# A change to a kernel

A Trainium2 kernel in Tile. Each change is traced through the code before it is run; then its result is given, and at the end why.

## The inputs

From the reference program:

~~~python
D_MODEL = 1024
BATCH = 1
SEQ = 512
DEPTH = 1
M_HEADS = 4
M_V_DIM = 128
M_QK_DIM = 64
M_CHUNK = 64
A_HEADS = 8
A_HEAD_DIM = 64
WINDOWS = (128, 512, 2048)
DILATIONS = (1, 4, 16)
ROT_DIM = A_HEAD_DIM // 4
ROPE_THETA = 500000.0
MIX_WIDTH = M_HEADS * M_V_DIM + A_HEADS * A_HEAD_DIM
IN_SPLITS = (M_HEADS * M_QK_DIM, M_HEADS * M_QK_DIM, M_HEADS * M_V_DIM, M_HEADS * M_V_DIM,
             4 * M_HEADS, A_HEADS * A_HEAD_DIM, A_HEADS * A_HEAD_DIM, A_HEADS * A_HEAD_DIM)
IN_COLS = sum(IN_SPLITS)
D_FF = 2816
N_MOD = 9
HALF_STEP = 0.5
EPS = 1e-6
NEG_INF = -1e30
kernel_name = 'hybrid_mlstm_dilated_attn_macaron_adaln'
_drawn_inputs = setup_inputs
def setup_inputs(seed: int = 0) -> dict:
    key = jax.random.key(seed)
    ks = jax.random.split(key, 20)
    f32 = jnp.float32
    def nrm(k, shape, scale):
        return jax.random.normal(k, shape, f32) * scale
    gate_bias = (nrm(ks[9], (DEPTH, 4, M_HEADS), 0.1)
                 + jnp.array([0.0, 1.0, 0.0, 1.0], f32)[None, :, None]
                 * jnp.linspace(3.0, 6.0, M_HEADS, dtype=f32)[None, None, :])
    return {
        'x': nrm(ks[0], (BATCH, SEQ, D_MODEL), 1.0),
        'c': nrm(ks[1], (BATCH, D_MODEL), 1.0),
        'w_ada': nrm(ks[2], (DEPTH, D_MODEL, N_MOD * D_MODEL), 0.5 * D_MODEL ** -0.5),
        'b_ada': nrm(ks[3], (DEPTH, N_MOD * D_MODEL), 0.02),
        'g_ffn1': 1.0 + nrm(ks[4], (DEPTH, D_MODEL), 0.02),
        'w_gu1': nrm(ks[5], (DEPTH, D_MODEL, 2 * D_FF), D_MODEL ** -0.5),
        'w_down1': nrm(ks[6], (DEPTH, D_FF, D_MODEL), D_FF ** -0.5),
        'g_mix': 1.0 + nrm(ks[7], (DEPTH, D_MODEL), 0.02),
        'w_in': nrm(ks[8], (DEPTH, D_MODEL, IN_COLS), D_MODEL ** -0.5),
        'gate_bias': gate_bias,
        'g_q': 1.0 + nrm(ks[10], (DEPTH, A_HEAD_DIM), 0.02),
        'g_k': 1.0 + nrm(ks[11], (DEPTH, A_HEAD_DIM), 0.02),
        'g_mh': 1.0 + nrm(ks[12], (DEPTH, M_HEADS * M_V_DIM), 0.02),
        'w_out': nrm(ks[13], (DEPTH, MIX_WIDTH, D_MODEL), MIX_WIDTH ** -0.5),
        'g_ffn2': 1.0 + nrm(ks[14], (DEPTH, D_MODEL), 0.02),
        'w_gu2': nrm(ks[15], (DEPTH, D_MODEL, 2 * D_FF), D_MODEL ** -0.5),
        'w_down2': nrm(ks[16], (DEPTH, D_FF, D_MODEL), D_FF ** -0.5),
        'g_final': 1.0 + nrm(ks[17], (DEPTH, D_MODEL), 0.02),
    }
def setup_inputs(seed=0):
    import zlib
    import numpy as np
    out = dict(_drawn_inputs(seed))
    spreads = {}
    factors = {'b_ada': 2.734,
     'g_ffn1': 8.0,
     'g_mix': 8.0,
     'g_q': 8.0,
     'g_k': 8.0,
     'g_mh': 64.0,
     'g_ffn2': 23.037,
     'g_final': 8.246}
    for name, (base, spread) in spreads.items():
        noise = np.random.default_rng([zlib.crc32(name.encode()), seed]).standard_normal(out[name].shape)
        drawn = base * np.exp(spread * noise) if base else spread * noise
        out[name] = __import__('jax').numpy.asarray(drawn.astype(out[name].dtype))
    for name, factor in factors.items():
        out[name] = (out[name] * factor).astype(out[name].dtype)
    return out
~~~

## The kernel

This version passes the check below. Parts that the changes do not touch are left out, as marked.

~~~python
import math
from contextlib import ExitStack
import concourse.bass as bass
from concourse import mybir
from concourse._compat import with_exitstack
from concourse.masks import make_identity
F32 = mybir.dt.float32
F32R = mybir.dt.float32r
BF16 = mybir.dt.bfloat16
AF = mybir.ActivationFunctionType
ALU = mybir.AluOpType
AX = mybir.AxisListType
P = 128
S = 512
D = 1024
KT = D // P
# ... lines 17 to 23 stand in the diff
AH = 8
HD = 64
EPS = 1e-6
BIG = 1e30
GROWS = 100
# ... lines 29 to 34 stand in the diff
    PSUM = bass.MemoryType.PSUM
# ... lines 36 to 44 stand in the diff
    nc.sync.dma_start(csb, t["c"].partition_broadcast(P))
    xt = []
    for k in range(KT):
        xk = act.tile([P, S], F32, tag="x", bufs=KT, name=f"x{k}")
        nc.sync.dma_start(xk, t["xT"][k])
        xt.append(xk)
    vecs = const.tile([P, t["vecs"].shape[1]], F32, name="vecs")
    nc.scalar.dma_start(vecs, t["vecs"])
    bada = vecs[:, 0:72]
    g_ffn1, g_mix, g_ffn2, g_final = (vecs[:, 72 + 8 * i:80 + 8 * i] for i in range(4))
# ... lines 55 to 57 left out
    ident = const.tile([P, P], F32, name="ident")
    make_identity(nc, ident)
    ones = const.tile([P, P], F32, name="ones")
    nc.vector.memset(ones, 1.0)
    epsc = const.tile([P, 1], F32, name="epsc")
# ... lines 63 to 65 left out
    def ada(j):
        w = wpool.tile([P, D], F32, tag="raw", bufs=5, name="w_ada")
        nc.sync.dma_start(w, t["w_ada"][j])
        junk = ep.tile([P, D], BF16, tag="junk", bufs=1, name="junk")
        nc.vector.scalar_tensor_tensor(junk, w, 1.0, csb, op0=ALU.mult, op1=ALU.mult,
                                       accum_out=mods[:, j:j + 1])
    def split_load(src, cols, raw_dma=None):
        raw = wpool.tile([P, 1024], F32, tag="raw", bufs=5, name="raw")
        (raw_dma or nc.sync).dma_start(raw[:, :cols], src)
        hi = wpool.tile([P, 1024], F32R, tag="hi", bufs=3, name="hi")
        nc.scalar.activation(hi[:, :cols], raw[:, :cols], AF.Copy)
        lo = wpool.tile([P, 1024], F32R, tag="lo", bufs=3, name="lo")
        nc.vector.tensor_sub(lo[:, :cols], raw[:, :cols], hi[:, :cols].bitcast(F32))
        return hi, lo
    def mm3(o, lh, ll, rh, rl, start, stop):
# ... lines 81 to 120 stand in the diff
            nc.vector.scalar_tensor_tensor(co[:, 0, k0:k1], mods[:, j_sc * 8 + k0:j_sc * 8 + k1], 1.0,
                                           bada[:, j_sc * 8 + k0:j_sc * 8 + k1], op0=ALU.add, op1=ALU.add)
            nc.vector.tensor_mul(co[:, 0, k0:k1], co[:, 0, k0:k1], g[:, k0:k1])
            nc.vector.tensor_add(co[:, 1, k0:k1], mods[:, j_sh * 8 + k0:j_sh * 8 + k1],
                                 bada[:, j_sh * 8 + k0:j_sh * 8 + k1])
    coef_tiles = {j: const.tile([P, 2, KT], F32, name=f"coef{j}") for j in (1, 4, 7)}
    gate_tiles = {j: const.tile([P, KT], F32, name=f"gate{j}") for j in (2, 5, 8)}
    def gate_coef(j, half):
        g = gate_tiles[j]
# ... lines 130 to 148 stand in the diff
                sg = fp.tile([P, S], F32, tag="sg", bufs=2, name="sg")
                nc.scalar.activation(sg, pg, AF.Silu)
                af = fp.tile([P, S], F32, tag="af", bufs=2, name="af")
                nc.vector.tensor_mul(af, sg, pu)
                h = fp.tile([P, S], F32R, tag="ah", bufs=HALF + 1, name="ah")
                nc.scalar.activation(h, af, AF.Copy)
                lo = fp.tile([P, S], F32R, tag="al", bufs=HALF + 1, name="al")
# ... lines 156 to 176 stand in the diff
                            k = 4 * q + kk
                            for i, o in enumerate((pg, pu)):
                                c = slice(kk * 256 + i * P, kk * 256 + (i + 1) * P)
                                mm3(o, hi[:, c], lo[:, c], *hs[k], k == 0, k == KT - 1)
                    swiglu(pg, pu)
                    fill(slot)
# ... lines 183 to 192 stand in the diff
                            c = slice((k - a) * P, (k - a + 1) * P)
                            mm3(o, hi[:, c], lo[:, c], ah[k], al[k], k == f0, k == f1 - 1)
                    nc.vector.scalar_tensor_tensor(xt[m], o, gate_tiles[j_gt][:, m:m + 1], xt[m],
                                                   op0=ALU.mult, op1=ALU.add)
                    if half == 1:
# ... lines 198 to 211 stand in the diff
        fill1.setdefault(4 + i * (slots - 4) // len(rest), []).append(j)
# ... lines 213 to 223 stand in the diff
        nc.scalar.dma_start(cst, t["rope"])
        nmask = mx.tile([P, 896], F32, name="nmask")
# ... lines 226 to 239 stand in the diff
        nc.vector.memset(gcol[64:80, :], 1.0)
        nc.vector.tensor_scalar(gcol[:, 0:1], gcol[:, 0:1], -(HD ** -0.5), None, op0=ALU.mult)
        rtab = mx.tile([P, 2, 2, NT, 16], F32, name="rtab")
        for i in range(2):
            g = grow[:, 16 * i:16 * i + 16]
            gb = g[:, None, :].to_broadcast([P, NT, 16])
            nc.gpsimd.tensor_mul(rtab[:, i, 0], cst[:, :, 0:16], gb)
            for a in range(2):
# ... lines 248 to 273 stand in the diff
                    ts = slice(i * P, (i + 1) * P)
                    for kk in range(2):
                        k = 2 * c + kk
                        w = slice(kk * 512, kk * 512 + 512)
# ... lines 278 to 299 stand in the diff
                nc.scalar.activation(sq, src[a], AF.Square)
                nc.vector.tensor_reduce(ssq[:, 0, a * AH:(a + 1) * AH],
                                        sq.rearrange("p (h d) -> p h d", d=HD), axis=AX.X, op=ALU.add)
            nc.vector.tensor_scalar(ssq[:, 1], ssq[:, 0], 1.0 / HD, EPS, op0=ALU.mult, op1=ALU.add)
            nc.scalar.activation(ssq[:, 2], ssq[:, 1], AF.Sqrt)
            nc.vector.reciprocal(ssq[:, 2], ssq[:, 2])
            newton(ssq[:, 2], ssq[:, 1], ssq[:, 3])
            xn = mx.tile([P, NT * MH * (DV + 1)], F32, tag="xn", bufs=1, name="xn")
            xn = xn[:, :NT * AH * HD].rearrange("p (a h d) -> p a h d", a=NT, h=AH)
# ... lines 309 to 315 stand in the diff
                    ss = rtab[:, i, 1, a, 8 * b:8 * b + 8][:, None, :].to_broadcast([P, AH, 8])
                    nc.gpsimd.tensor_mul(rot[:, 1, :, 8 * b:8 * b + 8], xn[:, a, :, 8 - 8 * b:16 - 8 * b], ss)
# ... lines 318 to 339 stand in the diff
        nc.vector.memset(gg, 0.0)
        lfb = mx.tile([P, 1], F32, name="lfb")
        nc.vector.tensor_copy(lfb[:GR], gbias[64:GROWS])
        zf = gps[64:GROWS]
        nc.vector.tensor_scalar(lf, zf, gbias[64:GROWS], None, op0=ALU.add)
        nc.scalar.activation(li, gps[0:GR], AF.Identity, bias=gbias[0:GR])
        nc.scalar.activation(gtmp, lf, AF.Abs)
        nc.scalar.activation(gtmp, gtmp, AF.Exp, scale=-1.0)
        nc.scalar.activation(gtmp, gtmp, AF.Ln, bias=1.0)
# ... lines 349 to 357 left out
        for d in range(2):
            r = slice(32 * d, 32 * d + 4)
            nc.vector.tensor_tensor_scan(along(gg, r, d), along(aa, r, d), along(aa, r, d), -3e38,
                                         op0=ALU.max, op1=ALU.max)
        nc.vector.tensor_add(m_, ff, gg)
        gst = mx.tile([P, S], F32R, name="gst")
        nc.vector.memset(gst.bitcast(F32), 0.0)
        nc.vector.tensor_copy(gst[0:GR], gg)
# ... lines 366 to 372 stand in the diff
            if i == 0:
# ... lines 374 to 380 stand in the diff
        def head_pair():
# ... lines 382 to 407 stand in the diff
                    o = 384 - a * P
                    nc.vector.tensor_tensor_reduce(pr, sc, nmask[:, o:o + S], 1.0, 3e38, ALU.add, ALU.min,
                                                   rd[:, 0, j, a:a + 1])
                    prob.append(pr)
                den = mx.tile([P, NT], F32, tag="den", bufs=2, name="den")
                for a in range(NT):
                    nc.scalar.activation(prob[a], prob[a], AF.Exp, bias=rd[:, 0, j, a:a + 1], scale=-1.0,
                                         accum_out=den[:, a:a + 1])
# ... lines 416 to 422 stand in the diff
                    if b % 2:
                        nc.vector.tensor_copy(pT, pt)
                    else:
                        nc.scalar.activation(pT, pt, AF.Copy)
                    pts.append(pT)
                h = 2 * p + j
                for a in range(NT):
                    for b in range(NT):
                        nc.tensor.matmul(ops[:, j, a], pts[b][:, a * P:(a + 1) * P],
                                         va[:, b, h * HD:(h + 1) * HD], start=b == 0, stop=b == NT - 1)
            osb = act.tile([P, S], F32, tag="hf", bufs=2, name="osb")
# ... lines 434 to 454 stand in the diff
        for a in range(NT):
            nc.any.tensor_copy(mv[:, a, :, 0:DV], vps[a].rearrange("p (h d) -> p h d", d=DV))
        hsum = [act.tile([P, S], F32, tag="hl", bufs=KT, name="hsum").rearrange("p (h d) -> p h d", h=MH)
                for _ in range(NT)]
        hss = mx.tile([P, 4, NT * MH], F32, name="hss")
        def part(e, d, b):
            if d == 0:
                return e[b][:, b * P:], b
            return e[b + 1][:, :(b + 1) * P], 0
        for h in range(MH):
# ... lines 465 to 488 stand in the diff
                    w, t0 = part(e, d, b)
# ... lines 490 to 496 stand in the diff
                        w, t0 = part(e, d, b)
                        o = (a - t0) * P
                        nc.tensor.matmul(num[:, 256 * d:256 * d + DV + 1], w[:, o:o + P], mv[:, b, h],
# ... lines 500 to 524 stand in the diff
                nc.tensor.transpose(pt[:, a * P:(a + 1) * P], hsum[a][:, h], ident)
            hf = act.tile([P, S], F32, tag="hf", bufs=2, name="hf")
            nc.vector.scalar_tensor_tensor(hf, pt, g_mh[:, h:h + 1], sig[h], op0=ALU.mult, op1=ALU.mult)
            hh, hl = head_pair()
            nc.scalar.activation(hh, hf, AF.Copy)
            nc.vector.tensor_sub(hl, hf, hh.bitcast(F32))
# ... lines 531 to 543 stand in the diff
    a = {}
    f = lambda v: np.ascontiguousarray(v)
    a["xT"] = f(np.asarray(x)[0].T.reshape(KT, P, S))
    a["c"] = f(np.asarray(c))
    a["w_ada"] = f(np.asarray(w_ada)[0].T.reshape(72, P, D))
    def cols(v):
        return np.asarray(v)[0].reshape(-1, P).T
    gb = np.zeros((P, 1), np.float32)
    gate_bias = np.asarray(gate_bias)[0]
    for row, kind in ((0, 0), (32, 2), (64, 1), (96, 3)):
        gb[row:row + MH, 0] = gate_bias[kind]
    gq, gk = np.asarray(g_q)[0], np.asarray(g_k)[0]
    two = np.stack([np.concatenate([gq, gq]), np.concatenate([gk, gk])], axis=1)
    a["vecs"] = f(np.concatenate([cols(b_ada), cols(g_ffn1), cols(g_mix), cols(g_ffn2), cols(g_final),
                                  cols(g_mh), gb, two], axis=1))
# ... lines 559 to 573 stand in the diff
        wg[:, :, row:row + MH] = g[:, :, kind].transpose(1, 0, 2)
    a["w_gate"] = f(wg.reshape(P, KT * GROWS))
    a["w_out"] = f(np.asarray(w_out)[0].reshape(2, 4, P, 4, 2, P).transpose(0, 3, 2, 4, 1, 5)
                   .reshape(2, 4, P, 1024))
# ... lines 578 to 584 stand in the diff
    inv = np.float32(500000.0) ** (np.float32(-2.0) * np.arange(half, dtype=np.float32) / np.float32(16))
    ang = (np.arange(S, dtype=np.float32)[:, None] * inv.astype(np.float32)[None, :]).astype(np.float32)
    cos, sin = np.cos(ang).astype(np.float32), np.sin(ang).astype(np.float32)
    rope = np.concatenate([cos, cos, -sin, sin], axis=1)
    a["rope"] = np.ascontiguousarray(rope.reshape(NT, P, 32).transpose(1, 0, 2))
    delta = np.abs(np.arange(896)[None, :] - 384 - np.arange(P)[:, None])
    count = np.zeros(delta.shape, np.int64)
# ... lines 592 to 606 stand in the diff
    import concourse.tile as _tile
    import numpy as _np
    from concourse.bass_utils import run_bass_kernel_spmd as _run
    nc = _bacc.Bacc("TRN2", target_bir_lowering=False, num_devices=1)
    arrays, aps = {}, {}
    for name, a in _layout(**{k: _np.asarray(v) for k, v in inputs.items()}).items():
# ... lines 613 to 621 left out
~~~

## The check

Each version is built for the chip and then run in the instruction-level simulator with its race detector on. The run must end, and the outputs must be finite and agree with the reference within bounds. A version can fail by a data race, a semaphore race, a deadlock, NaN or inf, wrong values, a read of memory that it has not written, or a refusal by the build. The simulator fills memory that was never written with NaN and refuses most reads of bytes that still belong to an earlier tile. Tile gives a tile its slot at its first write; tiles of one tag take their slots in the order in which the code first writes them, while other ready work may be reordered; a deadlock over slots is found when the kernel is built. The race detector takes semaphore waits and drains, with what follows from them, as order. Queue order serves between TensorE's matmuls and transposes, except in the row-tile case below; on another engine it does not order a compute instruction's write after an earlier compute instruction's read, whatever the distance. It also counts as data races, when nothing orders them, two engines on one PSUM bank and 32-partition quadrant, reads included; two matmuls from different row tiles of one tiling mode into one bank and quadrant; and two Pool instructions in which different Q7 cores both read or both write the same 16 partitions, the cores being counted from each operand's start partition. A wait on an engine's compute instruction covers its earlier compute instructions. Most reads of SBUF or PSUM bytes last written under another tensor's name are refused, padding included.

## Change 1, to the kernel above

~~~diff
--- before.py
+++ after.py
@@ -17,7 +17,7 @@
 NT = S // P
 DFF = 2816
 NF = DFF // P
-NFIRST = 3
+NFIRST = (3, 2)
 MH = 4
 DK = 64
 DV = 128
@@ -29,6 +29,7 @@
 GR = 36
 DOWN_CHUNKS = (((0, 6), (6, 11)), ((11, 17), (17, 22)))
 HALF = NF // 2
+LAST_CHUNKS = ((11, 15), (15, 19), (19, 22))
 @with_exitstack
 def layer(ctx: ExitStack, tc, t: dict, out):
     nc = tc.nc
@@ -36,9 +37,15 @@
     const = ctx.enter_context(tc.tile_pool(name="const", bufs=1))
     wpool = ctx.enter_context(tc.tile_pool(name="wpool", bufs=1))
     act = ctx.enter_context(tc.tile_pool(name="act", bufs=1))
-    psum = ctx.enter_context(tc.tile_pool(name="psum", bufs=8, space=PSUM))
-    def ps():
-        return psum.tile([P, S], F32, tag="ps", name="ps")
+    psum = ctx.enter_context(tc.tile_pool(name="psum", bufs=4, space=PSUM))
+    def ps(tag):
+        return psum.tile([P, S], F32, tag=f"ps{tag}", name="ps")
+    warm = const.tile([P, S], BF16, name="warm")
+    nc.vector.memset(warm, 0.0)
+    for _ in range(10):
+        nc.tensor.matmul(ps(1), warm[:, :P], warm, start=True, stop=True)
+    def open_bank(o):
+        nc.tensor.matmul(o, warm[:, :o.shape[0]], warm[:, :o.shape[1]], start=True, stop=False)
     early = ExitStack()
     ep = early.enter_context(tc.tile_pool(name="early", bufs=1))
     csb = ep.tile([P, D], F32, name="csb")
@@ -81,40 +88,41 @@
         nc.tensor.matmul(o, lh, rh, start=start, stop=False)
         nc.tensor.matmul(o, ll, rh, start=False, stop=False)
         nc.tensor.matmul(o, lh, rl, start=False, stop=stop)
-    sq_state = {}
-    def norm_add(key, k, xk):
-        sq = act.tile([P, S], F32, tag="sq", bufs=2, name="sq")
-        nc.scalar.activation(sq, xk, AF.Square)
+    WHOLE = slice(0, S)
+    HALVES = (slice(0, S // 2), slice(S // 2, S))
+    norms = {}
+    def norm_add(key, k, xk, cols=WHOLE):
+        n = norms.setdefault(key, {})
+        if k == 0:
+            n["acc"] = act.tile([P, S], F32, tag="sqacc", bufs=1, name="sqacc")
+        sq = n["acc"] if k == 0 else act.tile([P, S], F32, tag="sq", bufs=2, name="sq")
         if k == KT - 1:
-            sq_state[key]["last"] = sq
-        elif k == 0:
-            acc = act.tile([P, S], F32, tag="sqacc", bufs=1, name="sqacc")
-            nc.vector.tensor_copy(acc, sq)
-            sq_state[key] = {"acc": acc}
-        else:
-            acc = sq_state[key]["acc"]
-            nc.vector.tensor_add(acc, acc, sq)
-    def norm_rstd(key):
-        st = sq_state.pop(key)
-        sums = []
-        for src in (st["acc"], st["last"]):
-            pss = ps()
-            for i in range(NT):
-                nc.tensor.matmul(pss[:, i:i + 1], src[:, i * P:(i + 1) * P], ones[:, 0:1],
-                                 start=True, stop=True)
-            sums.append(pss)
-        small = act.tile([P, 5, NT], F32, tag="rs", bufs=2, name="rs")
-        nc.vector.tensor_scalar(small[:, 0], sums[0][:, :NT], 1.0 / D, EPS, op0=ALU.mult, op1=ALU.add)
-        nc.vector.scalar_tensor_tensor(small[:, 1], sums[1][:, :NT], 1.0 / D, small[:, 0],
-                                       op0=ALU.mult, op1=ALU.add)
-        nc.scalar.activation(small[:, 2], small[:, 1], AF.Sqrt)
-        nc.vector.reciprocal(small[:, 3], small[:, 2])
-        diag = act.tile([P, NT, P], F32, tag="diag", bufs=1, name="diag")
-        for i in range(NT):
-            nc.vector.tensor_scalar(diag[:, i], ident, small[:, 3, i:i + 1], None, op0=ALU.mult)
-        rb = ps()
-        nc.tensor.matmul(rb, ones, diag.rearrange("p a b -> p (a b)"), start=True, stop=True)
+            n[cols.start] = sq
+        nc.scalar.activation(sq[:, cols], xk[:, cols], AF.Square)
+        if 0 < k < KT - 1:
+            nc.vector.tensor_add(n["acc"][:, cols], n["acc"][:, cols], sq[:, cols])
+    def norm_rstd(key, cols, tag):
+        st = norms[key]
+        blocks = range(cols.start // P, cols.stop // P)
+        nb = len(blocks)
+        sums = ps(tag)[:, :nb]
+        open_bank(sums)
+        for last, src in enumerate((st["acc"], st[cols.start])):
+            for i, blk in enumerate(blocks):
+                nc.tensor.matmul(sums[:, i:i + 1], src[:, blk * P:(blk + 1) * P], ones[:, 0:1],
+                                 start=False, stop=bool(last) and i == nb - 1)
+        small = act.tile([P, 2, NT], F32, tag="rs", bufs=2, name="rs")
+        nc.scalar.activation(small[:, 0, :nb], sums, AF.Sqrt, bias=epsc, scale=1.0 / D)
+        nc.vector.reciprocal(small[:, 1, :nb], small[:, 0, :nb])
+        diag = act.tile([P, NT * P], F32, tag="tn", bufs=2, name="diag")[:, cols]
+        for i in range(nb):
+            nc.vector.tensor_scalar(diag[:, i * P:(i + 1) * P], ident, small[:, 1, i:i + 1], None, op0=ALU.mult)
+        rb = ps(tag)[:, :nb * P]
+        nc.tensor.matmul(rb, ones, diag, start=True, stop=True)
         return rb
+    dummy = const.tile([P, 1], F32, name="dummy")
+    def preload(func):
+        nc.scalar.activation(dummy, epsc, func)
     def coefs(g, j_sh, j_sc, ks):
         co = coef_tiles[j_sc]
         for k0, k1 in ks:
@@ -130,19 +138,41 @@
         nc.vector.tensor_add(g, mods[:, j * 8:j * 8 + 8], bada[:, j * 8:j * 8 + 8])
         if half:
             nc.vector.tensor_scalar(g, g, 0.5, None, op0=ALU.mult)
-    def modulated(k, rb, j_sc):
+    def modulated(k, j_sc, parts, into=None, hf_on_act=False):
         co = coef_tiles[j_sc]
-        tn = act.tile([P, S], F32, tag="tn", bufs=2, name="tn")
-        nc.vector.tensor_mul(tn, xt[k], rb)
-        hh = act.tile([P, S], F32R, tag="hh", bufs=KT, name="hh")
-        nc.scalar.activation(hh, tn, AF.Identity, bias=co[:, 1, k:k + 1], scale=co[:, 0, k:k + 1])
-        hf = act.tile([P, S], F32, tag="hf", bufs=2, name="hf")
-        nc.vector.tensor_scalar(hf, tn, co[:, 0, k:k + 1], co[:, 1, k:k + 1], op0=ALU.mult, op1=ALU.add)
-        hl = act.tile([P, S], F32R, tag="hl", bufs=KT, name="hl")
-        nc.vector.tensor_sub(hl, hf, hh.bitcast(F32))
+        sc, sh = co[:, 0, k:k + 1], co[:, 1, k:k + 1]
+        if into is None:
+            into = (act.tile([P, S], F32R, tag="hh", bufs=KT, name="hh"),
+                    act.tile([P, S], F32R, tag="hl", bufs=KT, name="hl"))
+        hh, hl = into
+        for c, rb in parts:
+            tn = act.tile([P, S], F32, tag="tn", bufs=2, name="tn")
+            nc.vector.tensor_mul(tn[:, c], xt[k][:, c], rb)
+            nc.scalar.activation(hh[:, c], tn[:, c], AF.Identity, bias=sh, scale=sc)
+            hf = act.tile([P, S], F32, tag="hf", bufs=2, name="hf")
+            if hf_on_act:
+                nc.scalar.activation(hf[:, c], tn[:, c], AF.Identity, bias=sh, scale=sc)
+            else:
+                nc.vector.tensor_scalar(hf[:, c], tn[:, c], sc, sh, op0=ALU.mult, op1=ALU.add)
+            nc.vector.tensor_sub(hl[:, c], hf[:, c], hh[:, c].bitcast(F32))
         return hh, hl
-    def ffn(n, rb, j_sc, j_gt, before_k, fill, norm_key):
+    def by_halves(key, j_sc, n_first, block):
+        hs = [None] * KT
+        rb = act.tile([P, S], F32, tag="rbs", bufs=1, name="rbs")
+        for cols in HALVES:
+            half = norm_rstd(key, cols, 1)
+            for k in range(n_first):
+                hs[k] = modulated(k, j_sc, [(cols, half)], hs[k])
+                block(k, hs[k], cols)
+            nc.scalar.activation(rb[:, cols], half, AF.Copy)
+        for k in range(n_first, KT):
+            hs[k] = modulated(k, j_sc, [(WHOLE, rb)])
+            block(k, hs[k], WHOLE)
+        return hs
+    def ffn(n, first, fill, j_sc, j_gt, norm_key):
         wa, wb, wd = t[f"w_guA{n}"], t[f"w_guB{n}"], t[f"w_down{n}"]
+        nf = NFIRST[n - 1]
+        per = 1024 // (256 * nf)
         with tc.tile_pool(name=f"ffn{n}", bufs=1) as fp:
             ah, al = [], []
             def swiglu(pg, pu):
@@ -156,21 +186,26 @@
                 nc.vector.tensor_sub(lo, af, h.bitcast(F32))
                 ah.append(h)
                 al.append(lo)
-            hs = []
-            acc = [ps() for _ in range(2 * NFIRST)]
-            for k in range(KT):
-                before_k(k)
-                hs.append(modulated(k, rb, j_sc))
-                hi, lo = split_load(wa[k], 256 * NFIRST)
-                for i in range(2 * NFIRST):
-                    c = slice(i * P, (i + 1) * P)
-                    mm3(acc[i], hi[:, c], lo[:, c], *hs[k], k == 0, k == KT - 1)
-            for i in range(NFIRST):
+            acc = [ps(i // 4) for i in range(2 * nf)]
+            if n == 2:
+                for o in acc:
+                    open_bank(o)
+            wts = {}
+            def block(k, h, cols):
+                if k % per == 0 and k // per not in wts:
+                    wts[k // per] = split_load(wa[k // per], 256 * nf * per)
+                hi, lo = wts[k // per]
+                for i in range(2 * nf):
+                    c = slice((k % per) * 256 * nf + i * P, (k % per) * 256 * nf + (i + 1) * P)
+                    mm3(acc[i][:, cols], hi[:, c], lo[:, c], h[0][:, cols], h[1][:, cols],
+                        n == 1 and k == 0, k == KT - 1)
+            hs = first(block)
+            for i in range(nf):
                 swiglu(acc[2 * i], acc[2 * i + 1])
             slot = 0
             for half in range(2):
-                for f in range(0 if half == 0 else HALF - NFIRST, HALF - NFIRST if half == 0 else NF - NFIRST):
-                    pg, pu = ps(), ps()
+                for f in range(0 if half == 0 else HALF - nf, HALF - nf if half == 0 else NF - nf):
+                    pg, pu = ps((f + 1) % 2), ps((f + 1) % 2)
                     for q in range(2):
                         hi, lo = split_load(wb[f, q], 1024)
                         for kk in range(4):
@@ -183,10 +218,9 @@
                     slot += 1
                 if half == 0:
                     gate_coef(j_gt, True)
-                f0 = DOWN_CHUNKS[half][0][0]
-                f1 = DOWN_CHUNKS[half][-1][1]
-                for m in range(KT):
-                    o = ps()
+                f0, f1 = half * HALF, (half + 1) * HALF
+                for m in range(KT if half == 0 else KT - 2):
+                    o = ps(m % 2)
                     for a, b in DOWN_CHUNKS[half]:
                         hi, lo = split_load(wd[m][:, a * P:b * P], (b - a) * P)
                         for k in range(a, b):
@@ -198,14 +232,39 @@
                         norm_add(norm_key, m, xt[m])
                     fill(slot)
                     slot += 1
+            preload(AF.Sqrt)
+            ms = (KT - 2, KT - 1)
+            wts = {}
+            for cols in HALVES:
+                outs = [ps(0)[:, cols] for _ in ms]
+                for a, b in LAST_CHUNKS:
+                    if a not in wts:
+                        wts[a] = split_load(wd[ms[0]:ms[1] + 1, :, a * P:b * P].rearrange("m p c -> p m c"),
+                                            2 * (b - a) * P)
+                    hi, lo = wts[a]
+                    for i in range(2):
+                        for k in range(a, b):
+                            c = slice((i * (b - a) + k - a) * P, (i * (b - a) + k - a + 1) * P)
+                            mm3(outs[i], hi[:, c], lo[:, c], ah[k][:, cols], al[k][:, cols],
+                                k == f0, k == f1 - 1)
+                for i, m in enumerate(ms):
+                    nc.vector.scalar_tensor_tensor(xt[m][:, cols], outs[i], gate_tiles[j_gt][:, m:m + 1],
+                                                   xt[m][:, cols], op0=ALU.mult, op1=ALU.add)
+                    norm_add(norm_key, m, xt[m], cols)
     for k in range(KT):
         norm_add("n1", k, xt[k])
-    rb1 = norm_rstd("n1")
-    def before1(k):
-        ada(8 + k)
-        ada(k)
-        coefs(g_ffn1, 0, 1, [(k, k + 1)])
-    slots = 2 * KT + NF - NFIRST - 2
+    preload(AF.Sqrt)
+    rb1 = norm_rstd("n1", WHOLE, 1)
+    def first1(block):
+        hs = []
+        for k in range(KT):
+            ada(8 + k)
+            ada(k)
+            coefs(g_ffn1, 0, 1, [(k, k + 1)])
+            hs.append(modulated(k, 1, [(WHOLE, rb1)], hf_on_act=True))
+            block(k, hs[k], WHOLE)
+        return hs
+    slots = 2 * KT + NF - NFIRST[0] - 4
     rest = list(range(24, 72))
     fill1 = {i: [16 + 2 * i, 17 + 2 * i] for i in range(4)}
     for i, j in enumerate(rest):
@@ -213,11 +272,10 @@
     def do_fill1(i):
         for j in fill1.get(i, []):
             ada(j)
-    ffn(1, rb1, 1, 2, before1, do_fill1, "n2")
+    ffn(1, first1, do_fill1, 1, 2, "n2")
     early.close()
     coefs(g_mix, 3, 4, [(0, KT)])
     gate_coef(5, False)
-    rb2 = norm_rstd("n2")
     with ExitStack() as mctx:
         mx = mctx.enter_context(tc.tile_pool(name="mixer", bufs=1))
         cst = mx.tile([P, NT, 32], F32, name="cst")
@@ -226,14 +284,8 @@
         nc.scalar.dma_start(nmask, t["nmask"])
         grow = mx.tile([P, 32], F32, name="grow")
         nc.scalar.dma_start(grow, t["g_rot"].partition_broadcast(P))
-        sel = mx.tile([P, 8, P], F32R, name="sel")
-        self32 = wpool.tile([P, 1024], F32, tag="raw", bufs=5, name="self32")
-        nc.scalar.dma_start(self32, t["sel"].rearrange("p a b -> p (a b)"))
-        nc.vector.tensor_copy(sel.rearrange("p a b -> p (a b)"), self32)
-        ident16 = mx.tile([P, P], BF16, name="ident16")
-        nc.vector.tensor_copy(ident16, ident)
-        tri = mx.tile([P, 2, P], BF16, name="tri")
-        nc.scalar.dma_start(tri, t["tri"])
+        sel = mx.tile([P, GR], F32R, name="sel")
+        nc.vector.tensor_add(sel[:GROWS], ident[:GROWS, 0:GR], ident[:GROWS, 64:GROWS])
         gcol = mx.tile([P, 2], F32, name="gcol")
         nc.vector.tensor_copy(gcol, gqk_raw)
         nc.vector.memset(gcol[0:16, :], 1.0)
@@ -248,26 +300,21 @@
                 o = slice(8 * a, 8 * a + 8)
                 gs = g[:, 8 - 8 * a:16 - 8 * a][:, None, :].to_broadcast([P, NT, 8])
                 nc.gpsimd.tensor_mul(rtab[:, i, 1, :, o], cst[:, :, 16 + 8 * a:24 + 8 * a], gs)
-        hs = [None] * KT
         def win(name, chunk):
             return split_load(t[name][chunk], 1024)
-        gps = ps()
-        qps = [ps() for _ in range(NT)]
-        wg_h, wg_l = split_load(t["w_gate"], KT * GROWS)
-        for c in range(4):
-            hi, lo = win("w_aq", c)
-            for kk in range(2):
-                k = 2 * c + kk
-                hs[k] = modulated(k, rb2, 4)
-                hh, hl = hs[k]
-                gsl = slice(k * GROWS, (k + 1) * GROWS)
-                mm3(gps[:GROWS], wg_h[:, gsl], wg_l[:, gsl], hh, hl, k == 0, k == KT - 1)
-                w = slice(kk * 512, kk * 512 + 512)
-                for i in range(NT):
-                    ts = slice(i * P, (i + 1) * P)
-                    mm3(qps[i], hh[:, ts], hl[:, ts], hi[:, w], lo[:, w], k == 0, k == KT - 1)
-        def token_major(name):
-            out_ps = [ps() for _ in range(NT)]
+        qps = [ps(0) for _ in range(NT)]
+        wq = {}
+        def q_block(k, h, cols):
+            if k // 2 not in wq:
+                wq[k // 2] = win("w_aq", k // 2)
+            hi, lo = wq[k // 2]
+            w = slice(k % 2 * 512, k % 2 * 512 + 512)
+            for i in range(cols.start // P, cols.stop // P):
+                ts = slice(i * P, (i + 1) * P)
+                mm3(qps[i], h[0][:, ts], h[1][:, ts], hi[:, w], lo[:, w], k == 0, k == KT - 1)
+        hs = by_halves("n2", 4, 4, q_block)
+        def token_major(name, tag):
+            out_ps = [ps(tag) for _ in range(NT)]
             for c in range(4):
                 hi, lo = win(name, c)
                 for i in range(NT):
@@ -278,22 +325,19 @@
                         mm3(out_ps[i], hs[k][0][:, ts], hs[k][1][:, ts], hi[:, w], lo[:, w],
                             k == 0, k == KT - 1)
             return out_ps
-        def feature_major(name):
-            out_ps = [ps() for _ in range(4)]
-            for c in range(4):
-                hi, lo = win(name, c)
-                for i in range(4):
-                    for kk in range(2):
-                        k = 2 * c + kk
-                        w = slice(kk * 512 + i * P, kk * 512 + (i + 1) * P)
-                        mm3(out_ps[i], hi[:, w], lo[:, w], *hs[k], k == 0, k == KT - 1)
-            return out_ps
+        def feature_major(name, m, tag, rows=P):
+            hi, lo = split_load(t[name] if m is None else t[name][m], KT * rows)
+            o = ps(tag)[:rows]
+            for k in range(KT):
+                w = slice(k * rows, (k + 1) * rows)
+                mm3(o, hi[:, w], lo[:, w], *hs[k], k == 0, k == KT - 1)
+            return o
         def newton(y, v, tmp):
             nc.vector.tensor_mul(tmp, y, y)
             nc.vector.tensor_mul(tmp, tmp, v)
             nc.vector.tensor_scalar(tmp, tmp, -0.5, 1.5, op0=ALU.mult, op1=ALU.add)
             nc.vector.tensor_mul(y, y, tmp)
-        def qk_norm(src, i):
+        def qk_norm(src, i, tag):
             ssq = mx.tile([P, 4, NT * AH], F32, tag="ssq", bufs=2, name="ssq")
             for a in range(NT):
                 sq = act.tile([P, S], F32, tag="sq", bufs=2, name="sq")
@@ -309,7 +353,7 @@
             for a in range(NT):
                 r = ssq[:, 2, a * AH:(a + 1) * AH][:, :, None].to_broadcast([P, AH, HD])
                 nc.vector.tensor_mul(xn[:, a], src[a].rearrange("p (h d) -> p h d", d=HD), r)
-                rot = mx.tile([P, 2, AH, 16], F32, tag="rot", bufs=2, name="rot")
+                rot = mx.tile([P, 2, AH, 16], F32, tag="rot", bufs=1, name="rot")
                 cc = rtab[:, i, 0, a][:, None, :].to_broadcast([P, AH, 16])
                 nc.gpsimd.tensor_mul(rot[:, 0], xn[:, a, :, 0:16], cc)
                 for b in range(2):
@@ -318,22 +362,16 @@
                 nc.gpsimd.tensor_add(xn[:, a, :, 0:16], rot[:, 0], rot[:, 1])
             res = []
             for p in range(AH // 2):
-                pt = ps()
+                pt = ps(tag)
                 for a in range(NT):
                     nc.tensor.transpose(pt[:, a * P:(a + 1) * P], xn[:, a, 2 * p:2 * p + 2, :], ident)
                 xT = mx.tile([P, S], F32, tag="qkT", bufs=8, name="qkT")
                 nc.scalar.activation(xT, pt, AF.Copy, scale=gcol[:, i:i + 1])
                 res.append(xT)
             return res
-        qT = qk_norm(qps, 0)
-        kps = token_major("w_ak")
-        kT = qk_norm(kps, 1)
-        mo = feature_major("w_mo")
-        sig = []
-        for h in range(MH):
-            sg = mx.tile([P, S], F32, tag="sig", bufs=MH, name="sig")
-            nc.scalar.activation(sg, mo[h], AF.Sigmoid)
-            sig.append(sg)
+        kps = token_major("w_ak", 1)
+        gps = feature_major("w_gate", None, 0, GROWS)
+        qT = qk_norm(qps, 0, 0)
         li, lf, ff, aa = (mx.tile([P, S], F32, tag="prob", bufs=5, name="gt")[:GR] for _ in range(4))
         gg, m_, gtmp, zero = (mx.tile([P, S], F32, tag="probT", bufs=5, name="gt")[:GR] for _ in range(4))
         nc.vector.memset(ff, 0.0)
@@ -366,7 +404,7 @@
         nc.vector.tensor_sub(gst[64:GROWS], gg, gst[0:GR].bitcast(F32))
         amT = mx.tile([P, 2, NT, GR], F32, name="amT")
         for i, src in enumerate((aa, m_)):
-            pt = ps()
+            pt = ps(0)
             for a in range(NT):
                 nc.tensor.transpose(pt[:, a * GR:(a + 1) * GR], src[:, a * P:(a + 1) * P], ident[:GR, :GR])
             dst = amT[:, i].rearrange("p a b -> p (a b)")
@@ -374,7 +412,8 @@
                 nc.vector.tensor_copy(dst, pt[:, :NT * GR])
             else:
                 nc.scalar.activation(dst, pt[:, :NT * GR], AF.Exp, scale=-1.0)
-        vps = token_major("w_av")
+        vps = token_major("w_av", 0)
+        kT = qk_norm(kps, 1, 1)
         va = mx.tile([P, NT, AH * HD], F32, name="va")
         for a in range(NT):
             nc.any.tensor_copy(va[:, a], vps[a])
@@ -382,26 +421,34 @@
             return (mx.tile([P, S], F32R, tag="hmh", bufs=4, name="hmh"),
                     mx.tile([P, S], F32R, tag="hml", bufs=4, name="hml"))
         def out_proj(half, hm):
-            for c in range(4):
-                hi, lo = split_load(t["w_out"][half, c], 1024)
+            def block(m, i, w, cols, o):
+                for kk in range(4):
+                    c = slice(i * 512 + kk * P, i * 512 + (kk + 1) * P)
+                    mm3(o[:, cols], w[0][:, c], w[1][:, c], hm[kk][0][:, cols], hm[kk][1][:, cols],
+                        kk == 0, kk == 3)
+                nc.vector.scalar_tensor_tensor(xt[m][:, cols], o[:, cols], gate_tiles[5][:, m:m + 1],
+                                               xt[m][:, cols], op0=ALU.mult, op1=ALU.add)
+                if half == 0:
+                    norm_add("n3", m, xt[m], cols)
+            for c in range(4 if half else 2):
+                w = split_load(t["w_out"][half, c], 1024)
                 for i in range(2):
-                    m = 2 * c + i
-                    o = ps()
-                    for kk in range(4):
-                        w = slice(i * 512 + kk * P, i * 512 + (kk + 1) * P)
-                        mm3(o, hi[:, w], lo[:, w], *hm[kk], kk == 0, kk == 3)
-                    nc.vector.scalar_tensor_tensor(xt[m], o, gate_tiles[5][:, m:m + 1], xt[m],
-                                                   op0=ALU.mult, op1=ALU.add)
-                    if half == 0:
-                        norm_add("n3", m, xt[m])
+                    block(2 * c + i, i, w, WHOLE, ps(0))
+            if half == 0:
+                preload(AF.Sqrt)
+                ws = [split_load(t["w_out"][half, c], 1024) for c in (2, 3)]
+                for cols in HALVES:
+                    for c in range(2):
+                        for i in range(2):
+                            block(4 + 2 * c + i, i, ws[c], cols, ps(0))
         def attention(p):
-            ops = ps().rearrange("p (j a d) -> p j a d", j=2, a=NT)
+            ops = ps(1).rearrange("p (j a d) -> p j a d", j=2, a=NT)
             rd = mx.tile([P, 2, 2, NT], F32, tag="rd", bufs=2, name="rd")
             for j in range(2):
                 rows = slice(64 * j, 64 * j + 64)
                 prob = []
                 for a in range(NT):
-                    sc = ps()
+                    sc = ps(1)
                     nc.tensor.matmul(sc, qT[p][rows, a * P:(a + 1) * P], kT[p][rows, :],
                                      start=True, stop=True)
                     pr = mx.tile([P, S], F32, tag="prob", bufs=5, name="prob")
@@ -416,7 +463,7 @@
                 nc.vector.reciprocal(rd[:, 1, j], den)
                 pts = []
                 for b in range(NT):
-                    pt = ps()
+                    pt = ps(1)
                     for a in range(NT):
                         nc.tensor.transpose(pt[:, a * P:(a + 1) * P], prob[a][:, b * P:(b + 1) * P], ident)
                     pT = mx.tile([P, S], F32, tag="probT", bufs=5, name="probT")
@@ -434,21 +481,25 @@
             osb = osb.rearrange("p (a j d) -> p a j d", a=NT, j=2)
             nc.vector.tensor_mul(osb.rearrange("p a j d -> p j a d"), ops,
                                  rd[:, 1][:, :, :, None].to_broadcast([P, 2, NT, HD]))
-            pt = ps()
+            pt = ps(1)
             for a in range(NT):
                 nc.tensor.transpose(pt[:, a * P:(a + 1) * P], osb[:, a], ident)
             hh, hl = head_pair()
             nc.scalar.activation(hh, pt, AF.Copy)
             nc.vector.tensor_sub(hl, pt, hh.bitcast(F32))
             return hh, hl
-        out_proj(1, [attention(p) for p in range(AH // 2)])
-        mqk = feature_major("w_mqk")
+        ha = [attention(p) for p in range(AH // 2)]
+        sig = []
+        for h in range(MH):
+            sg = mx.tile([P, S], F32, tag="sig", bufs=MH, name="sig")
+            nc.scalar.activation(sg, feature_major("w_mo", h, 0), AF.Sigmoid)
+            sig.append(sg)
         mqT = []
         for i in range(4):
-            x = mx.tile([P, S], F32, tag="qkT", bufs=8, name="mqk")
-            nc.scalar.activation(x, mqk[i], AF.Copy, scale=1.0 if i < 2 else DK ** -0.5)
+            x = mx.tile([P, S], F32, tag="mqk", bufs=4, name="mqk")
+            nc.scalar.activation(x, feature_major("w_mqk", i, 0), AF.Copy, scale=1.0 if i < 2 else DK ** -0.5)
             mqT.append(x)
-        vps = token_major("w_mv")
+        vps = token_major("w_mv", 0)
         mv = mx.tile([P, NT * MH * (DV + 1)], F32, tag="xn", bufs=1, name="mv")
         mv = mv.rearrange("p (a h d) -> p a h d", a=NT, h=MH)
         nc.vector.memset(mv[:, :, :, DV:DV + 1], 1.0)
@@ -465,24 +516,20 @@
             rows = slice(64 * (h % 2), 64 * (h % 2) + 64)
             e = [act.tile([P, S], F32, tag="hh", bufs=KT, name="e") for _ in range(NT + 1)]
             for d in range(2):
-                r = 4 * d + h
                 col = 32 * d + h
-                gu, gm = ps(), ps()
-                nc.tensor.matmul(gu, sel[:GROWS, r], gst[:GROWS], start=True, stop=True)
-                nc.tensor.matmul(gm, sel[:GROWS, r], gst[:GROWS], start=True, stop=False)
-                nc.tensor.matmul(gm, ident16, tri[:, d][:, None, :].to_broadcast([P, NT, P]),
-                                 start=False, stop=True)
+                g = ps(1)
+                nc.tensor.matmul(g, sel[:GROWS, col:col + 1].to_broadcast([GROWS, P]), gst[:GROWS], start=True, stop=True)
                 for b in range(NT):
-                    ab = amT[:, 0, b, col:col + 1]
                     w, t0 = part(e, d, b)
-                    dg = (b - t0) * P
-                    nc.scalar.activation(w[:, dg:dg + P], gm[:, b * P:(b + 1) * P], AF.Exp, bias=ab, scale=-1.0)
-                    if d == 0 and b < NT - 1:
-                        nc.scalar.activation(w[:, P:], gu[:, (b + 1) * P:], AF.Exp, bias=ab, scale=-1.0)
-                    if d == 1 and b > 0:
-                        nc.scalar.activation(w[:, :dg], gu[:, :dg], AF.Exp, bias=ab, scale=-1.0)
+                    n = w.shape[1]
+                    nc.scalar.activation(w, g[:, t0 * P:t0 * P + n], AF.Exp,
+                                         bias=amT[:, 0, b, col:col + 1], scale=-1.0)
+                    dg = w[:, (b - t0) * P:(b - t0 + 1) * P]
+                    sign = 1 if d == 0 else -1
+                    nc.gpsimd.affine_select(out=dg, in_=dg, compare_op=ALU.is_ge, fill=0.0, base=0,
+                                            pattern=[[sign, P]], channel_multiplier=-sign)
             for b in range(NT):
-                qk = ps()
+                qk = ps(1)
                 nc.tensor.matmul(qk, mqT[2 + h // 2][rows, b * P:(b + 1) * P], mqT[h // 2][rows, :],
                                  start=True, stop=True)
                 for d in range(2):
@@ -490,7 +537,7 @@
                     n = w.shape[1]
                     nc.vector.tensor_mul(w, w, qk[:, t0 * P:t0 * P + n])
             for a in range(NT):
-                num = ps()
+                num = ps(1)
                 for d in range(2):
                     bs = list(range(0, a + 1)) if d == 0 else list(range(a, NT))
                     for b in bs:
@@ -500,25 +547,27 @@
                                          start=b == bs[0], stop=b == bs[-1])
                 dn = mx.tile([P, 2], F32, tag="dn", bufs=2, name="dn")
                 nv = num.rearrange("p (d x) -> p d x", d=2)
-                nc.scalar.activation(dn, nv[:, :, DV], AF.Abs)
-                for d in range(2):
-                    nc.vector.tensor_max(dn[:, d:d + 1], dn[:, d:d + 1],
-                                         amT[:, 1, a, 32 * d + h:32 * d + h + 1])
+                nc.vector.scalar_tensor_tensor(dn, nv[:, :, DV], -1.0, amT[:, 1, a, h:h + 33:32],
+                                               op0=ALU.mult, op1=ALU.max)
+                nc.vector.tensor_max(dn, nv[:, :, DV], dn)
                 nc.vector.reciprocal(dn, dn)
                 hb = mx.tile([P, DV], F32, tag="hb", bufs=2, name="hb")
-                nc.scalar.activation(hb, nv[:, 1, :DV], AF.Copy, scale=dn[:, 1:2])
+                nc.vector.tensor_scalar(hb, nv[:, 1, :DV], dn[:, 1:2], None, op0=ALU.mult)
                 nc.vector.scalar_tensor_tensor(hsum[a][:, h], nv[:, 0, :DV], dn[:, 0:1], hb,
                                                op0=ALU.mult, op1=ALU.add)
-                hj = mx.tile([P, DV], BF16, tag="hj", bufs=1, name="hj")
-                nc.scalar.activation(hj, hsum[a][:, h], AF.Square,
-                                     accum_out=hss[:, 0, a * MH + h:a * MH + h + 1])
+        out_proj(1, ha)
+        for a in range(NT):
+            sq = act.tile([P, S], F32, tag="sq", bufs=2, name="sq")
+            nc.scalar.activation(sq, hsum[a].rearrange("p h d -> p (h d)"), AF.Square)
+            nc.vector.tensor_reduce(hss[:, 0, a * MH:(a + 1) * MH], sq.rearrange("p (h d) -> p h d", h=MH),
+                                    axis=AX.X, op=ALU.add)
         nc.vector.tensor_scalar(hss[:, 1], hss[:, 0], 1.0 / DV, EPS, op0=ALU.mult, op1=ALU.add)
         nc.scalar.activation(hss[:, 2], hss[:, 1], AF.Sqrt)
         nc.vector.reciprocal(hss[:, 2], hss[:, 2])
         newton(hss[:, 2], hss[:, 1], hss[:, 3])
         hm = []
         for h in range(MH):
-            pt = ps()
+            pt = ps(1)
             for a in range(NT):
                 i = a * MH + h
                 nc.vector.tensor_scalar(hsum[a][:, h], hsum[a][:, h], hss[:, 2, i:i + 1], None, op0=ALU.mult)
@@ -531,13 +580,14 @@
             hm.append((hh, hl))
         out_proj(0, hm)
     coefs(g_ffn2, 6, 7, [(0, KT)])
-    rb3 = norm_rstd("n3")
-    ffn(2, rb3, 7, 8, lambda k: None, lambda i: None, "n4")
-    rb4 = norm_rstd("n4")
-    for m in range(KT):
-        y = act.tile([P, S], F32, tag="tn", bufs=2, name="y")
-        nc.vector.scalar_tensor_tensor(y, xt[m], g_final[:, m:m + 1], rb4, op0=ALU.mult, op1=ALU.mult)
-        nc.sync.dma_start(out[m], y)
+    ffn(2, lambda block: by_halves("n3", 7, 4, block), lambda i: None, 7, 8, "n4")
+    for cols in HALVES:
+        rb4 = norm_rstd("n4", cols, 1)
+        for m in range(KT):
+            y = act.tile([P, S], F32, tag="hh", bufs=KT, name="y")[:, cols]
+            nc.vector.scalar_tensor_tensor(y, xt[m][:, cols], g_final[:, m:m + 1], rb4,
+                                           op0=ALU.mult, op1=ALU.mult)
+            nc.sync.dma_start(out[m][:, cols], y)
 def _layout(x, c, w_ada, b_ada, g_ffn1, w_gu1, w_down1, g_mix, w_in, gate_bias, g_q, g_k, g_mh,
             w_out, g_ffn2, w_gu2, w_down2, g_final):
     import numpy as np
@@ -559,15 +609,20 @@
     a["g_rot"] = f(np.concatenate([gq[:16], gk[:16]])[None, :])
     for n, gu, dn in ((1, w_gu1, w_down1), (2, w_gu2, w_down2)):
         w = np.asarray(gu)[0].reshape(KT, P, 2, NF, P).transpose(3, 0, 1, 2, 4)
-        a[f"w_guA{n}"] = f(w[:NFIRST].transpose(1, 2, 0, 3, 4).reshape(KT, P, NFIRST * 256))
-        a[f"w_guB{n}"] = f(w[NFIRST:].reshape(NF - NFIRST, 2, 4, P, 256).transpose(0, 1, 3, 2, 4)
-                           .reshape(NF - NFIRST, 2, P, 1024))
+        nf = NFIRST[n - 1]
+        per = 1024 // (256 * nf)
+        a[f"w_guA{n}"] = f(w[:nf].transpose(1, 2, 0, 3, 4).reshape(KT // per, per, P, nf * 256)
+                           .transpose(0, 2, 1, 3).reshape(KT // per, P, per * nf * 256))
+        a[f"w_guB{n}"] = f(w[nf:].reshape(NF - nf, 2, 4, P, 256).transpose(0, 1, 3, 2, 4)
+                           .reshape(NF - nf, 2, P, 1024))
         a[f"w_down{n}"] = f(np.asarray(dn)[0].reshape(NF, P, KT, P).transpose(2, 1, 0, 3)
                             .reshape(KT, P, NF * P))
     w = np.asarray(w_in)[0]
-    offs = dict(w_mqk=0, w_mv=512, w_mo=1024, w_aq=1552, w_ak=2064, w_av=2576)
+    offs = dict(w_mv=512, w_aq=1552, w_ak=2064, w_av=2576)
     for name, o in offs.items():
         a[name] = f(w[:, o:o + 512].reshape(4, 2, P, 512).transpose(0, 2, 1, 3).reshape(4, P, 1024))
+    for name, o in dict(w_mqk=0, w_mo=1024).items():
+        a[name] = f(w[:, o:o + 512].reshape(KT, P, 4, P).transpose(2, 1, 0, 3).reshape(4, P, 1024))
     g = w[:, 1536:1552].reshape(KT, P, 4, MH)
     wg = np.zeros((P, KT, GROWS), w.dtype)
     for row, kind in ((0, 0), (32, 2), (64, 1), (96, 3)):
@@ -578,7 +633,6 @@
     a.update(_constants())
     return a
 def _constants():
-    import ml_dtypes
     import numpy as np
     a = {}
     half = HD // 8
@@ -592,15 +646,6 @@
     for w, d in ((128, 1), (512, 4), (2048, 16)):
         count += (delta % d == 0) & (delta // d <= w // (2 * d))
     a["nmask"] = np.where(count > 0, -np.log(np.maximum(count, 1).astype(np.float64)), BIG).astype(np.float32)
-    sel = np.zeros((P, 8, P), np.float32)
-    for r in range(8):
-        row = 32 * (r // 4) + r % 4
-        sel[row, r] = 1.0
-        sel[64 + row, r] = 1.0
-    a["sel"] = sel
-    s, tt = np.arange(P)[:, None], np.arange(P)[None, :]
-    tri = np.stack([np.where(s > tt, BIG, 0.0), np.where(s < tt, BIG, 0.0)], axis=1)
-    a["tri"] = tri.astype(ml_dtypes.bfloat16)
     return a
 def kernel(**inputs):
     import concourse.bacc as _bacc
~~~

### Trace

1. The hunks in order.
- `NFIRST = (3, 2)`, `LAST_CHUNKS`: new chunking.
- PSUM pool: tags `ps0` and `ps1`, four banks each; bf16 `warm`, ten warm-up matmuls, `open_bank`.
- `norm_add`/`norm_rstd`: column ranges, one `sums` bank, `diag` in tag `tn`; `preload` writes `dummy`.
- `modulated`, `by_halves`, tag `rbs`.
- `ffn`: `acc` over both tags, last two `m` done by halves from a 3-D DMA.
- `first1`, `slots`.
- Mixer: `sel` built from `ident`; `qps`, `kps`, `gps`, `vps` retagged and reordered; `rot` bufs 1.
- `out_proj` by halves; tag `mqk`; `affine_select` replaces `tri`; `dn`, `hb` on VectorE; `out_proj(1, ha)` moved after the head loop.
- Final norm by halves, `y` in tag `hh`; layouts.

2. PSUM slots in ffn 1. `acc[0..3]` take the four `ps0` slots; `acc[4..5]`, `rb1` and `sums` take `ps1`. The warm-up tiles have no readers and `sums` frees after its Sqrt. Four at most are live. In ffn 2, `acc` has 4 tiles in `ps0` and `norm_rstd` uses `ps1` alone.

3. PSUM slots in the mixer. `qps` hold all of `ps0`. `gps = feature_major("w_gate", None, 0, GROWS)` is written next in `ps0` and needs a `qps` slot. Does `qk_norm(qps, 0, 0)` free them without `ps0`? Its Squares, reduces and the `xn[:, a]` multiplies need `sq`, `ssq`, `xn`, `rot` only, and its `pt = ps(0)` come after `gps` in write order. `gps` then holds one slot while the four `pt` rotate over three. The `w_gate` weights hold one `hi` slot, with nothing in `qk_norm` needing `hi`. `kps` hold `ps1` until `qk_norm(kps, 1, 1)`, which needs `xn` freed by the q transposes in `ps0`. Those depend only on `qps` being released. No cycle.

4. `vps = token_major("w_av", 0)` needs four `ps0` slots: `gps` is freed by `lf` and `li`, the `amT` tiles by their copies. `w_mv` `vps` free into `mv`, tag `xn`, which the k transposes release. Attention holds `ops` plus three rotating `ps1` slots; each `sc` frees after its reduce.

5. `hi`/`lo` have bufs=3. `by_halves("n2", 4, 4, q_block)` keeps `wq[0]`, `wq[1]` across both halves, then loads 2 and 3: two held, one rotating. ffn 2: `per = 1024 // 512 = 2`, the same two. The tail holds three chunks across halves, exactly 3, and the earlier weights are consumed by then. `ws` holds 2.

6. Tag `sq`, bufs=2, in the ffn tail. Half 0 takes A (m=6, freed after its add) and B (m=7, kept as `n[0]`). Half 1 takes C (m=6) in A's slot and D (m=7) in C's slot after its add. B and D stay until `norm_rstd`. The next `sq` writer is `qk_norm`, after both. In `out_proj(0)`, each half takes m=4,5,6,7: after half 0 one slot stays held, and half 1 rotates through the other to m=7. The count fits.

7. Accumulation flags. `sums`: `open_bank` writes zeros with start, later matmuls add, each column getting `acc` and last. For ffn 2, `open_bank(o)` covers 512 columns and `n == 1 and k == 0` is false, so both halves add. `qps[i]` get `start` once, since each token block lies in one half. Tail `outs` are fresh tiles per half, with `f0, f1 = 11, 22`. In `num`, direction 0 finishes before direction 1 starts; per the Trainium skill, PSUM, a start clears bits and leaves data.

8. `diag = ...[:, cols]` is a 256-wide view indexed `i * P`, with nb=2: in bounds and fully written. `hh`, `hl` for k<4 are written per half and read per half; `rbs` is complete before k=4. `acc` columns are complete per half for m≤6.

9. One PSUM bank, two engines: `half` is read by VectorE `tensor_mul` and by the ScalarE Copy. Tile serializes same-bank pairs of two engines within a tile, so these are ordered. `dn` and `hb` now read `num` on VectorE only, one PSUM input each. `h:h + 33:32` gives columns h and h+32, stop at most 36.

10. `slots = 16 + 22 - 3 - 4 = 31`. `fill` runs 8+8+11+6 = 33 times. The last index is 4 + 47·27//48 = 30, in range. `gate_coef(2)` follows slot 7, and `mods` 16..23 are filled in slots 0..3.

11. Tail DMA: source `[128, 2, 512]` into `raw[:, :1024]`; chunk widths 4,4,3 give 1024, 1024, 768. The column formula `(i * (b - a) + k - a) * P` matches m-major order. How the builder matches differing ranks is not printed; element counts agree. `w_guA` for n=2: row k=2c+kk lies at offset `(k % per) * 512`, matching the transpose. `w_mqk`, `w_mo` become `[m, p, k, col]`, matching `k * rows`.

12. `sel[r, c] = (r==c) + (r==64+c)` picks `gst` rows col and 64+col, as the old constant did. As `lhsT` it has step 0 over 128 columns in float32r. The Trainium skill does not say whether a zero-step stationary operand is refused; its Tensor page gives a step range including 0 for fast load of non-fp32 weights. This stays a build risk, unproven.

13. `affine_select`: d=0 keeps column − partition ≥ 0, d=1 the reverse, equal to the old `tri` masks. In and out start at partition 0, so each core keeps its partitions. `e[b]` d=0 uses columns `b*P:`, and d=1 of b−1 uses `:b*P`: disjoint.

14. The mask removal changes what Exp sees. Before, masked entries had `BIG` added and gave 0. Now `exp(a_s − g_t)` runs on the non-causal half of the diagonal block, where `g_t`, a running max, need not bound `a_s`. Can it overflow? fp32 exp overflows above about 88.7. `g_mix` is scaled by 8 and (1+scale) has rms near 1.05, so gate pre-activations have deviation near 8.5. With forget biases 3 to 6, log-sigmoid averages about −2.1 per step for bias 3 and −1.2 for bias 6. The lines forming `aa` and `ff` (349 to 357) are left out. The printed `m_ = ff + gg` with `gg` the max-scan of `aa` fixes `ff` as cumulative log-forget and `aa = li − ff`. Over 127 steps `aa` rises by 150 to 270, far above 88.7. The Exp writes inf into `w` for s−t beyond roughly 40 to 75.

15. Does the inf survive? `affine_select` with `fill=0.0` selects, so those entries become 0 before `tensor_mul(w, w, qk...)`; Tile orders the in-place write. The outputs would be finite. Still, inf is produced on the way as an activation result and is read by the Pool instruction as input, which the failure list counts.

16. Space: `sel` shrinks by almost 4 KiB, `diag`, `tri`, `ident16` go; `mqk` adds 8 KiB, `rbs` 2, `warm` 1. The total cannot be formed from the printed lines. The final `y` tiles, sixteen in eight `hh` slots, free after each DMA.

17. Weighing. No slot cycle, unwritten read or flag error was found. Build risks are the zero-step `sel` operand and mixer space, both only possible. The overflow in the unmasked Exp is certain for these inputs on every schedule; the doubt is whether a transient inf, later replaced by 0, stops the run. The forecast is inf on the way, with a pass the next most likely.

Verdict before the run: it produces NaN or inf (chance of passing: 42 in 100).

### Result

The version produced NaN or inf.

~~~text
NonfiniteError: dt.float32@ps_4678_set:[[512, 128], [1, 512]]_acted has 2340 nonfinite elements, 3.570556640625%
~~~

## Trying a fix

Step 14 found this overflow. `ps_4678` is likely `g`: a 512-column Exp input fits `d == 0, b == 0` or `d == 1, b == 3`. The 2340 elements are 3.57% of 128 x 512, fewer than the 8128 that `affine_select` discards only after the Exp.

~~~diff
--- before.py
+++ after.py
@@ -523,7 +523,9 @@
                     w, t0 = part(e, d, b)
                     n = w.shape[1]
-                    nc.scalar.activation(w, g[:, t0 * P:t0 * P + n], AF.Exp,
+                    nc.scalar.activation(w, g[:, t0 * P:t0 * P + n], AF.Identity,
                                          bias=amT[:, 0, b, col:col + 1], scale=-1.0)
                     dg = w[:, (b - t0) * P:(b - t0 + 1) * P]
+                    nc.vector.tensor_scalar(dg, dg, 60.0, None, op0=ALU.min)
+                    nc.scalar.activation(w, w, AF.Exp)
                     sign = 1 if d == 0 else -1
                     nc.gpsimd.affine_select(out=dg, in_=dg, compare_op=ALU.is_ge, fill=0.0, base=0,
~~~

The exponent is formed in `w` and capped at 60 in the diagonal block, so Exp stays finite there. Kept entries have exponents at or below zero apart from rounding, so the cap changes none of them, and `affine_select` still zeroes the rest. No tile or byte is added, and `g` keeps ScalarE as its only reader. The remaining risk is a later fault, in `out_proj`, the halved norms or ffn 2, that the stop hid. Chance of passing: 77 in 100.

The patched version passed the check.

The pass confirms that capping the exponent in the diagonal block, so that the Exp result stays finite, clears the error; the patched version was not run on a chip. Which `d` and `b` the message meant stays open. The cap removes the overflow itself, and `affine_select` still masks. It gives up the single ScalarE pass over each `w`: an Identity, a VectorE min and an in-place Exp now follow one another. The printed lines show no second place to mend.

## Why change 1 failed

The deciding rule comes from the message: a nonfinite activation result stops the run there, before a later instruction can overwrite it. The old kernel was protected because `gm` received `tri` (`BIG`) by matmul ahead of the diagonal Exp.

Likely only the checker objects, since `fill=0.0` replaces those entries before `tensor_mul(w, w, ...)`. The Trainium skill, ScalarE: Activation LUTs, says that out-of-range inputs are clamped to ±max, so the chip may not yield the inf.

The trace in hindsight. Step 14 decided it, and its overflow is borne out by the pass. Its range "roughly 40 to 75" holds the offset near 60 that the count implies: offsets of 60 or more number 2346 entries in one block. It rested on left-out lines for `aa` and `ff` and on estimated gate statistics.

Step 17's doubt is settled: a transient inf stops the run, at the activation itself, before the Pool read that step 15 also cited. The build accepted the zero-step `sel` operand, the tail DMA and the space (steps 12, 11, 16). The patched version keeps all three and passes, which settles nothing about the chip. Its pass also bears out step 13's reading of `affine_select`, since that call alone now masks the diagonal blocks.

To carry over. When a change moves a causal mask from before an Exp to after it, bound the exponent on the masked entries with the real input scales, because a running-max stabilizer covers only the unmasked side. An fp32 exponent above about 88.7 there stops this check even if a later select would overwrite the value.
